# A change to a kernel

A Trainium2 kernel in raw Bass. Each change is traced through the code before it is run; then its result is given, and at the end why.

## The inputs

From the reference program:

~~~python
D_MODEL = 1024
BATCH = 1
SEQ = 256
DEPTH = 2
CHUNK = 64
N_A_LAYERS = DEPTH // 2
N_B_LAYERS = DEPTH - N_A_LAYERS
N_DENSE_LAYERS = (DEPTH + 1) // 2
N_MOE_LAYERS = DEPTH // 2
A_HEADS = 8
A_HEAD_DIM = D_MODEL // A_HEADS
A_WIDTH = A_HEADS * A_HEAD_DIM
A_CONV = 4
A_IN_COLS = 4 * A_WIDTH + 2 * A_HEADS
B_Q_HEADS = 16
B_KV_HEADS = 4
B_HEAD_DIM = 64
B_GROUP = B_Q_HEADS // B_KV_HEADS
WINDOW = 128
WINDOW_CHUNKS = WINDOW // CHUNK
BAND = (WINDOW_CHUNKS + 1) * CHUNK
REL_BUCKETS = 32
REL_MAX_DIST = 128
D_FF = 2816
N_EXPERTS = 8
TOP_K = 2
D_FF_EXPERT = 3584
MOE_BLOCK = 256
EPS = 1e-6
kernel_name = "hybrid_yoco_deltanet_swa_sink_moe"
_drawn_inputs = setup_inputs
def setup_inputs(seed: int = 0) -> dict:
    key = jax.random.key(seed)
    ks = iter(jax.random.split(key, 32))
    f32 = jnp.float32
    def nrm(shape, scale):
        return jax.random.normal(next(ks), shape, f32) * scale
    def gain(shape):
        return 1.0 + nrm(shape, 0.02)
    dt = jnp.exp(jax.random.uniform(next(ks), (N_A_LAYERS, A_HEADS), f32,
                                    math.log(1e-3), math.log(1e-1)))
    return {
        "x": nrm((BATCH, SEQ, D_MODEL), 1.0),
        "attn_norm_w": gain((DEPTH, D_MODEL)),
        "ffn_norm_w": gain((DEPTH, D_MODEL)),
        "a_w_in": nrm((N_A_LAYERS, D_MODEL, A_IN_COLS), D_MODEL ** -0.5),
        "a_conv_w": nrm((N_A_LAYERS, A_CONV, 3 * A_WIDTH), A_CONV ** -0.5),
        "a_a_log": jnp.log(jax.random.uniform(next(ks), (N_A_LAYERS, A_HEADS), f32, 1.0, 16.0)),
        "a_dt_bias": dt + jnp.log(-jnp.expm1(-dt)),
        "a_onorm_w": gain((N_A_LAYERS, A_HEAD_DIM)),
        "a_w_out": nrm((N_A_LAYERS, A_WIDTH, D_MODEL), A_WIDTH ** -0.5),
        "kv_norm_w": gain((D_MODEL,)),
        "w_kv": nrm((D_MODEL, 2 * B_KV_HEADS * B_HEAD_DIM), D_MODEL ** -0.5),
        "b_w_q": nrm((N_B_LAYERS, D_MODEL, B_Q_HEADS * B_HEAD_DIM), D_MODEL ** -0.5),
        "b_sinks": nrm((N_B_LAYERS, B_Q_HEADS), 0.5),
        "b_w_o": nrm((N_B_LAYERS, B_Q_HEADS * B_HEAD_DIM, D_MODEL), (B_Q_HEADS * B_HEAD_DIM) ** -0.5),
        "rel_bias": nrm((REL_BUCKETS, B_Q_HEADS), 0.5),
        "ffn_w_gate": nrm((N_DENSE_LAYERS, D_MODEL, D_FF), D_MODEL ** -0.5),
        "ffn_w_up": nrm((N_DENSE_LAYERS, D_MODEL, D_FF), D_MODEL ** -0.5),
        "ffn_w_down": nrm((N_DENSE_LAYERS, D_FF, D_MODEL), D_FF ** -0.5),
        "moe_router": nrm((N_MOE_LAYERS, D_MODEL, N_EXPERTS), D_MODEL ** -0.5),
        "moe_w_gate": nrm((N_MOE_LAYERS, N_EXPERTS, D_MODEL, D_FF_EXPERT), D_MODEL ** -0.5),
        "moe_w_up": nrm((N_MOE_LAYERS, N_EXPERTS, D_MODEL, D_FF_EXPERT), D_MODEL ** -0.5),
        "moe_w_down": nrm((N_MOE_LAYERS, N_EXPERTS, D_FF_EXPERT, D_MODEL), D_FF_EXPERT ** -0.5),
        "final_norm_w": gain((D_MODEL,)),
    }
def setup_inputs(seed=0):
    import zlib
    import numpy as np
    out = dict(_drawn_inputs(seed))
    spreads = {}
    factors = {'kv_norm_w': 4.477, 'b_sinks': 40.213, 'final_norm_w': 7.971}
    for name, (base, spread) in spreads.items():
        noise = np.random.default_rng([zlib.crc32(name.encode()), seed]).standard_normal(out[name].shape)
        drawn = base * np.exp(spread * noise) if base else spread * noise
        out[name] = __import__('jax').numpy.asarray(drawn.astype(out[name].dtype))
    for name, factor in factors.items():
        out[name] = (out[name] * factor).astype(out[name].dtype)
    return out
~~~

## The kernel

This version passes the check below. Parts that the changes do not touch are left out, as marked.

~~~python
import math
from contextlib import ExitStack
import numpy as np
import concourse.bass as bass
from concourse import mybir
F32 = mybir.dt.float32
F32R = mybir.dt.float32r
I32 = mybir.dt.int32
U32 = mybir.dt.uint32
ALU = mybir.AluOpType
ACT = mybir.ActivationFunctionType
AX = mybir.AxisListType
P = 128
T, D = 256, 1024
NT, KT = T // P, D // P
C = 64
NC = T // C
# ... lines 18 to 25 left out
FF, FS = 2816, 256
E, TOPK = 8, 2
FE, ES = 3584, 512
NF, NE = FF // FS, FE // ES
BLOCK = 128
OVER = TOPK * T // (BLOCK + 1)
ITEMS = E + OVER
EPS = 1e-6
LEVELS = 6
def bucket_table():
    rel = np.arange(RELS) - (2 * C + C - 1)
    nb = BUCKETS // 2
    exact = nb // 2
    dist = np.abs(rel)
    far = np.maximum(dist, 1).astype(np.float32)
    large = exact + (np.log(far / np.float32(exact)) / np.float32(math.log(MAX_DIST / exact))
                     * np.float32(nb - exact)).astype(np.int32)
    large = np.minimum(large, nb - 1)
    return np.where(rel > 0, nb, 0) + np.where(dist < exact, dist, large)
def constants():
    parts, at, off = [], {}, 0
    def add(name, a):
        nonlocal off
        full = np.zeros((P, a.shape[1]), np.float32)
        full[:a.shape[0]] = a
        at[name] = (off, a.shape[1])
        off += a.shape[1]
        parts.append(full)
    r = np.arange(P)
    same = (r[:, None] // C) == (r[None, :] // C)
# ... lines 56 to 61 stand in the diff
    add("upto", same & (r[:, None] <= r[None, :]))
    add("chunk_ones", same)
    for par in range(2):
        add(f"chunk{par}", np.broadcast_to(r[:, None] // C == par, (P, P)))
# ... lines 66 to 68 left out
    add("iota", np.broadcast_to(r[None, :], (P, P)))
# ... lines 70 to 75 left out
    hot = np.zeros((BUCKETS, RELS + 1))
    hot[bucket_table(), np.arange(RELS)] = 1.0
    add("bucket_hot", hot)
    return np.ascontiguousarray(np.concatenate(parts, axis=1).astype(np.float32)), at
class Chain:
    def __init__(self, eng, sem):
        self.eng, self.sem, self.base, self.n = eng, sem, 0, 0
# ... lines 83 to 92 left out
def trunk(nc, ins, consts, cat, out):
    ctx = ExitStack()
    with ctx:
        def sb(name, shape, dt=F32):
            return ctx.enter_context(nc.sbuf_tensor(name, shape, dt))
        def sem(name):
            return ctx.enter_context(nc.semaphore(name))
        slot0 = -(-nc.sbuf_base // 64) * 64
        slot_space = sb("slot_space", [P, 3 * KT * 512 + 16])
        slot = [nc.alloc_sbuf_tensor_at(f"weights{k}", [P, KT * 512], F32, offset=slot0 + 4 * k * KT * 512)
                for k in range(3)]
        h = sb("h", [P, NT, D])
        xt0 = -(-nc.sbuf_base // 64) * 64
        xt_space = sb("xt_space", [P, KT * T + 16])
        xt = nc.alloc_sbuf_tensor_at("xt", [P, KT, T], F32, offset=xt0)
        xn0 = -(-nc.sbuf_base // 64) * 64
        xn_space = sb("xn_space", [P, NT * D + 16])
        xn = nc.alloc_sbuf_tensor_at("xn", [P, NT, D], F32, offset=xn0)
        rows = [sb(f"norm_row{k}", [P, D]) for k in range(2)]
        cst = sb("cst", [P, consts.shape[1]])
        sm = sb("sm", [P, 832])
        router = sb("router", [P, KT, E])
        e_item = sb("e_item", [1, ITEMS + 1], I32)
        n_item = sb("n_item", [1, 1], I32)
        top_idx = sb("top_idx", [P, NT, 8], U32)
        ws0 = -(-nc.sbuf_base // 64) * 64
        ws = nc.alloc_sbuf_tensor_at("ws", [P, 28672], F32, offset=ws0)
        def rounded(name, words, at):
            return nc.alloc_sbuf_tensor_at(name, [P, words], F32R, offset=at)
        whi = [rounded(f"weights_hi{k}", 4096, ws0 + 4 * o_) for k, o_ in enumerate((20480, 16384, 8192))]
        wlo = [rounded(f"weights_lo{k}", 4096, ws0 + 4 * o_) for k, o_ in enumerate((24576, 12288, 4096))]
# ... lines 124 to 126 left out
        x0h = rounded("qkv_x_hi", KT * T, ws0 + 4 * 24064)
        x0l = rounded("qkv_x_lo", KT * T, xn0)
        hTh = rounded("hidden_hi", 512, ws0 + 4 * 1024)
        hTl = rounded("hidden_lo", 512, ws0 + 4 * 1536)
        xth = rounded("x_hi", KT * T, xt0)
        xtl = rounded("x_lo", KT * T, ws0 + 4 * 2048)
# ... lines 133 to 138 stand in the diff
            return cst[:, o:o + n]
        def view(t, off, *dims):
            n = 1
            for d in dims:
                n *= d
            v = t[:, off:off + n]
            if len(dims) == 2:
                return v.rearrange("p (a b) -> p a b", b=dims[1])
            if len(dims) == 3:
                return v.rearrange("p (a b c) -> p a b c", b=dims[1], c=dims[2])
            return v
# ... lines 150 to 154 left out
        d4 = [view(s, 0, 4, D) for s in slot]
        kq = view(ws, 0, 2, H, T)
        vT = view(ws, 4096, H, T)
        conv = view(ws, 6144, 2, T)
        sq = view(ws, 6656, 2, H, T)
# ... lines 160 to 178 left out
        S = view(ws, 27136, H, DH)
# ... lines 180 to 185 left out
        qT2 = view(ws, 2048, PAIRS, T)
        kT2 = view(ws, 4096, KVH, T)
        kN = view(ws, 14336, 2, T)
        vS = view(ws, 5120, NT, T)
        biasR = view(ws, 6144, PAIRS, BAND)
        bias = view(ws, 7680, PAIRS, BAND)
        sc = [view(ws, 9216 + 2048 * k, PAIRS, T) for k in range(2)]
        pT = [view(ws, 13312 + 512 * k, 4, P) for k in range(2)]
        Pm = view(ws, 2048, NT, P)
# ... lines 195 to 200 stand in the diff
        alog = view(sm, 120, 8)
        dtb = view(sm, 128, 8)
        beta = view(sm, 136, NT, 8)
# ... lines 204 to 208 left out
        kbs = view(sm, 280, NU)
        ssq = view(sm, 712, 2, NU)
        rkq = view(sm, 744, 2, NU)
# ... lines 212 to 217 stand in the diff
        sink = view(sm, 344, PAIRS)
        mxa = view(sm, 352, PAIRS)
        den = view(sm, 368, PAIRS)
# ... lines 221 to 229 left out
        wgt = view(sm, 492, NT, 8)
        pos = view(sm, 508, NT, 8)
# ... lines 232 to 236 left out
        ei = view(sm, 566, ITEMS + 1)
        posi = view(sm, 600, NT, ITEMS + 1)
        wi = view(sm, 640, NT, ITEMS + 2)
        posc = view(sm, 690, NT)
# ... lines 241 to 248 left out
        s_ss, s_rstd, s_xn, s_tp = sem("s_ss"), sem("s_rstd"), sem("s_xn"), sem("s_tp")
# ... lines 250 to 252 left out
        s_h = sem("s_h")
# ... lines 254 to 280 left out
            sem(n) for n in ("s_sc", "s_scb", "s_sub", "s_exp", "s_esk", "s_p", "s_pt", "s_pTc", "s_pv", "s_oT2"))
        s_aw = sem("s_aw")
        s_router, s_log, s_gd, s_ge, s_selr, s_posmm, s_items = (
# ... lines 284 to 289 stand in the diff
        s_out = sem("s_out")
        s_first, s_first_f = sem("s_first"), sem("s_first_f")
        PRE = [3, 3, 3]
# ... lines 293 to 302 left out
        moe = Mlp(m_g, m_u, m_t, m_d, m_act, m_hid, m_hT, m_hTl, NF, KT * ES)
# ... lines 304 to 309 left out
        def _(sp):
            sp.dma_start(h[:, :, :], ins["x"][0].rearrange("(t p) d -> p t d", p=P)).then_inc(s_x, 16)
            def load(k, dst, src, free=None, count=0):
                if free is not None:
                    sp.wait_ge(free, count)
                sp.dma_start(dst, src).then_inc(loaded[k], 16)
            sp.wait_ge(s_const, 16)
# ... lines 317 to 326 left out
            df = view(slot[2], 0, 2, D)
            def ffn_gu(k, w, s, free, count):
                load(k, gf[k], w[:, bass.ds(s * FS, FS)].rearrange("(k p) n -> p k n", p=P), free, count)
            def ffn_d(s, free, count):
                load(2, df, wd[bass.ds(s * FS, FS), :].rearrange("(k p) n -> p k n", p=P), free, count)
            ffn_gu(1, wu, 0, s_gate_mm, 4)
            sp.dma_start(first_gate, cols(wg, 0, FS)).then_inc(s_first_f, 16)
# ... lines 334 to 336 left out
            with sp.Fori(2, NF) as s:
# ... lines 338 to 345 left out
            sp.wait_ge(f_g, NF)
            sp.dma_start(view(first_chunk, 0, KT, ES), cols(mg[0], 0, ES)).then_inc(s_first, 16)
            load(0, g8[0], cols(ins["b_w_o"][0], 0, 512), s_vmm2, 1)
            load(1, g8[1], cols(ins["b_w_o"][0], 512, 512), s_qmm, 2)
# ... lines 350 to 355 stand in the diff
            def e_load(i, e, e1, last):
                def gu(k, w, x, f, s):
                    load(k, g8[k], w[bass.ds(x, 1), :, bass.ds(f * ES, ES)].rearrange("e (k p) n -> p (e k) n", p=P),
                         w_lo[k], s * 2 + 2 * NF)
                def dn(f, s):
                    load(2, d4[2],
                         md[bass.ds(e, 1), bass.ds(f * ES, ES), :].rearrange("e (k p) n -> p (e k) n", p=P),
                         w_lo[2], s * 2 + 2 * NF)
                with sp.Fori(2, NE) as f:
                    gu(0, mg, e, f, i * NE + f)
                    gu(1, mu, e, f, i * NE + f)
                    dn(f - 1, i * NE + (f - 1))
                if not last:
                    gu(0, mg, e1, 0, i * NE + NE)
                    gu(1, mu, e1, 0, i * NE + NE)
                dn(NE - 1, i * NE + (NE - 1))
                if not last:
                    gu(0, mg, e1, 1, i * NE + (NE + 1))
                    gu(1, mu, e1, 1, i * NE + (NE + 1))
                    load(2, d4[2],
                         md[bass.ds(e1, 1), 0:ES, :].rearrange("e (k p) n -> p (e k) n", p=P),
                         w_lo[2], i * (2 * NE) + (2 * NE + 2 * NF))
            with sp.Fori(0, n_more) as i:
                e = sp.value_load(e_item[0:1, bass.ds(i, 1)], min_val=0, max_val=E - 1)
                e1 = sp.value_load(e_item[0:1, bass.ds(i + 1, 1)], min_val=0, max_val=E - 1)
                e_load(i, e, e1, False)
            e = sp.value_load(e_item[0:1, bass.ds(n_more, 1)], min_val=0, max_val=E - 1)
            e_load(n_more, e, e, True)
            for t in range(NT):
                sp.wait_ge(s_xn, 2 * 5 + t + 1)
                sp.dma_start(out[0, t * P:(t + 1) * P, :], xn[:, t, :]).then_inc(s_out, 16)
            sp.wait_ge(s_out, 16 * NT)
        @block.gpsimd
        def _(pool):
# ... lines 390 to 398 left out
            half2 = K("minus_half")
            def norm_rstd(k):
                for t in range(NT):
                    pool.wait_ge(s_ss, 2 * k + t + 1)
                    rstd(rs[:, k, t:t + 1], ss[:, k, t:t + 1], half2[:, 0:1], s_rstd, 1.0 / D)
# ... lines 404 to 406 left out
            for c in range(1, 6):
                pool.wait_ge(q_hi, 2 * c)
                w_ = slice(2048, 4096)
                pool.tensor_tensor(qlo[c % 3][:, w_], slot[c % 3][:, w_], qhi[(c + 1) % 2][:, w_].bitcast(F32),
                                   ALU.subtract).then_inc(q_lop, 1)
# ... lines 412 to 415 left out
            pool.tensor_tensor(dbeta, many(K("eye64"), NU), wide(brk, C), ALU.mult).then_inc(s_dbeta, 1)
            pool.wait_ge(s_rkq, 1)
            pool.tensor_tensor(drq, many(K("eye64"), NU), wide(rkq[:, 1, :], C), ALU.mult).then_inc(s_dbeta, 1)
# ... lines 419 to 421 left out
            xg = xn[:, :, :].rearrange("p t (h d) -> p (t h) d", d=DH)
# ... lines 423 to 427 left out
            for k in range(1, 5):
                norm_rstd(k)
                if k == 1:
                    pool.wait_ge(s_browc, 1)
                    pool.dma_start(bias_rows.ap(), view(ws, 18432, RELS + 1)[0:QH, :]).then_inc(s_bdram, 16)
                    pool.wait_ge(s_bdram, 16)
                    for hp in range(2):
# ... lines 435 to 440 stand in the diff
            link = Chain(act, ach)
            names = [ins["attn_norm_w"][0:1, :], ins["ffn_norm_w"][0:1, :], None,
                     ins["attn_norm_w"][1:2, :], ins["ffn_norm_w"][1:2, :], None]
            names[2] = ins["kv_norm_w"].rearrange("(a n) -> a n", a=1)
            names[5] = ins["final_norm_w"].rearrange("(a n) -> a n", a=1)
            def row_load(k):
                if k >= 2:
                    act.wait_ge(s_xn, 2 * (k - 2) + 2)
                act.dma_start(rows[k % 2][:, :], names[k].to_broadcast([P, D])).then_inc(s_row[k % 2], 16)
            def squares(k, h_done=None, base=0, tiles=range(NT)):
                for t in tiles:
                    if h_done is not None:
# ... lines 453 to 456 left out
            def turned(k, groups=range(4)):
                if k not in NATIVE:
                    for g in groups:
                        t, q = divmod(g, 2)
                        act.wait_ge(s_tp, 4 * k + g + 1)
                        act.activation(view(xth, 0, KT, T)[:, 4 * q:4 * q + 4, t * P:(t + 1) * P],
                                       bank[6 + q][:, :].rearrange("p (a b) -> p a b", b=P),
                                       ACT.Copy).then_inc(s_xth, 1)
                    return
                for g in (0, 2):
                    act.wait_ge(s_tp, 4 * k + g + 1)
                    act.activation(xt[:, 0:4, (g // 2) * P:(g // 2 + 1) * P],
                                   bank[6][:, :].rearrange("p (a b) -> p a b", b=P), ACT.Copy).then_inc(s_xta, 1)
            xt_junk = view(ws, 0, D)
# ... lines 471 to 474 left out
            act.dma_start(wtail, w_in[0][:, 4 * D:4 * D + 16].rearrange("(k p) n -> p k n", p=P)).then_inc(s_tlin, 16)
# ... lines 476 to 480 left out
            for t in range(NT):
                act.wait_ge(s_xta, t + 1)
                act.wait_ge(s_xtv, t + 1)
                act.activation(view(x0h, 0, KT, T)[:, :, t * P:(t + 1) * P], xt[:, :, t * P:(t + 1) * P],
                               ACT.Copy).then_inc(s_x0h, 1)
            def q_round(c):
# ... lines 487 to 489 left out
                for j in range(2):
                    w_ = slice(2048 * j, 2048 * j + 2048)
                    act.activation(qhi[(c + 1) % 2][:, w_], slot[c % 3][:, w_], ACT.Copy).then_inc(q_hi, 1)
# ... lines 493 to 502 left out
            act.activation(beta, tail[:, :, 0:8], ACT.Exp, scale=-1.0).then_inc(s_bexp, 1)
# ... lines 504 to 507 left out
            act.activation(nx, nx, ACT.Ln, bias=K("one")).then_inc(s_soft, 1)
# ... lines 509 to 528 left out
            for lv in range(1, LEVELS):
                for g in range(2):
                    n = 2 * lv + g
                    act.wait_ge(s_X, n + 1)
                    act.activation(xs[:, g * 8:(g + 1) * 8, :], bank[g][:, :].rearrange("p (a b) -> p a b", b=C),
                                   ACT.Copy).then_inc(s_xs, 1)
            for g in range(2):
                act.wait_ge(s_wmm, g + 1)
                for par in range(2):
                    act.activation(wT[:, 8 * g:8 * g + 8, par, :], bank[2 + par][:, :].rearrange("p (a b) -> p a b", b=C),
                                   ACT.Copy).then_inc(s_w, 1)
# ... lines 540 to 552 left out
            for g in range(4):
                act.wait_ge(s_otp, g + 1)
                act.activation(xt[:, 4 * (g % 2):4 * (g % 2) + 4, (g // 2) * P:(g // 2 + 1) * P],
                               bank[(5, 7, 0, 1)[g]][:, :].rearrange("p (a b) -> p a b", b=P),
                               ACT.Copy).then_inc(s_ot, 1)
            def w_round(m, k, s, freed=None, count=0):
# ... lines 559 to 563 left out
                for j in range(2):
                    act.activation(whi[k][:, j * n:(j + 1) * n], slot[k][:, j * n:(j + 1) * n],
                                   ACT.Copy).then_inc(w_hi[k], 1)
            w_round(ffn, 1, 0)
            act.wait_ge(s_first_f, 16)
            for j in range(2):
                act.activation(view(whi[0], 1024 * j, 4, FS), first_gate[:, 4 * j:4 * j + 4, :],
                               ACT.Copy).then_inc(w_hi[0], 1)
# ... lines 572 to 581 left out
            def hid_round(m, s):
                act.wait_ge(m.t, s + 1)
                act.activation(hTh[:, :], bank[2][:, :], ACT.Copy).then_inc(m.hT, 1)
            def rounds(m, s, extra=None, more=True, down=True):
                silu(m, s)
                hid_round(m, s - 1)
                if more:
                    w_round(m, 0, s + 1, m.g, s + 1)
                    w_round(m, 1, s + 1, m.u, s + 1)
                if extra is not None:
                    extra()
                if down:
                    w_round(m, 2, s, m.d, s)
# ... lines 595 to 603 left out
            squares(2, s_h, 4)
# ... lines 605 to 607 left out
            act.activation(kN.rearrange("p a b -> p (a b)"), bank[0][:, :], ACT.Copy).then_inc(s_kT, 1)
            kT4 = kT2.rearrange("p (j par) t -> p j par t", par=2)
            own, other = (view(bank[b], 0, 2, T) for b in (0, 1))
            for par in range(2):
                act.activation(kT4[par * C:par * C + C, :, par, :], own[par * C:par * C + C, :, :], ACT.Copy)
            act.wait_ge(s_kmm, 2)
            for par in range(2):
                a = act.activation(kT4[C - par * C:P - par * C, :, par, :], other[C - par * C:P - par * C, :, :],
                                   ACT.Copy)
# ... lines 617 to 620 left out
            for g in range(4):
                act.wait_ge(s_qmm, g + 1)
                act.activation(qT2[:, 2 * g:2 * g + 2, :], bank[3 + g % 2][:, :].rearrange("p (a b) -> p a b", b=T),
                               ACT.Copy, scale=HD ** -0.5).then_inc(s_qT, 1)
# ... lines 625 to 630 left out
            for n in range(NC):
                for g in range(PAIRS // 2):
# ... lines 633 to 640 left out
                    if nk == 1 or w == P:
                        act.activation(dst[0:w, 0:2 * nk, :], src[0:w, 0:2 * nk, :], ACT.Copy).then_inc(s_pTc, 2)
                    else:
                        act.activation(dst[:, 0:2, :], src[:, 0:2, :], ACT.Copy).then_inc(s_pTc, 1)
                        act.activation(dst[0:w, 2:4, :], src[0:w, 2:4, :], ACT.Copy).then_inc(s_pTc, 1)
            act.wait_ge(s_first, 16)
            for j in range(2):
                w_ = slice(2048 * j, 2048 * j + 2048)
                act.activation(whi[0][:, w_], first_chunk[:, w_], ACT.Copy).then_inc(w_hi[0], 1)
            squares(4, s_h, 8)
            turned(4)
            w_round(moe, 1, 0)
            act.wait_ge(s_gd, 1)
            act.activation(gt[:, :, 1], gt[:, :, 1], ACT.Exp).then_inc(s_ge, 1)
            def gathered(n):
# ... lines 656 to 671 stand in the diff
                if not last:
                    rounds(moe, s0 + NE, extra=lambda: out_half(i))
            gathered(0)
            silu(moe, 0, True)
            w_round(moe, 0, 1, m_g, 1)
            w_round(moe, 1, 1, m_u, 1)
            w_round(moe, 2, 0)
            act.wait_ge(s_items, 1)
            n_more = act.value_load(n_item[0:1, 0:1], min_val=E - 1, max_val=ITEMS - 1)
            with act.Fori(0, n_more) as i:
                e_pass(i, False)
# ... lines 683 to 690 stand in the diff
            link = Chain(dve, vch)
            def norm_x(k, t):
                if t == 0:
                    dve.wait_ge(s_row[k % 2], 16 * (k // 2 + 1))
                dve.wait_ge(s_rstd, 2 * k + t + 1)
                dve.scalar_tensor_tensor(out=xn[:, t, :], in0=h[:, t, :], scalar=rs[:, k, t:t + 1],
                                         in1=rows[k % 2][:, :], op0=ALU.mult, op1=ALU.mult).then_inc(s_xn, 1)
# ... lines 698 to 710 left out
            def convolve(ct):
# ... lines 712 to 715 left out
                link(dve.tensor_scalar(dst, src[:, 0:T], cw[:, 72 + ct:73 + ct], None, ALU.mult))
                for sh in range(1, CONV):
                    w = (CONV - 1 - sh) * 24 + ct
                    i_ = dve.scalar_tensor_tensor(out=dst[:, sh:T], in0=src[:, 0:T - sh], scalar=cw[:, w:w + 1],
                                                  in1=dst[:, sh:T], op0=ALU.mult, op1=ALU.add)
# ... lines 721 to 724 left out
                if ct == 0:
                    for t in range(NT):
                        dve.wait_ge(s_x0h, t + 1)
                        v = lambda x: view(x, 0, KT, T)[:, :, t * P:(t + 1) * P]
                        dve.tensor_tensor(v(x0l), xt[:, :, t * P:(t + 1) * P], v(x0h).bitcast(F32),
                                          ALU.subtract).then_inc(s_x0l, 1)
                if ct % 4 == 0 and ct < 20:
                    c = ct // 4 + 1
                    dve.wait_ge(q_hi, 2 * c - 1)
                    dve.tensor_tensor(qlo[c % 3][:, 0:2048], slot[c % 3][:, 0:2048],
                                      qhi[(c + 1) % 2][:, 0:2048].bitcast(F32), ALU.subtract).then_inc(q_lo, 1)
# ... lines 736 to 755 left out
            dve.tensor_tensor(lgtri, many(K("tri"), NU), wide(lgf, C), ALU.mult).then_inc(s_lgtri, 1)
# ... lines 757 to 802 left out
            for lv in range(LEVELS):
                for g in range(2):
# ... lines 805 to 807 left out
                    dve.tensor_tensor(um[:, us, :], U[:, us, :], many(K(f"level{lv}"), 8), ALU.mult).then_inc(s_um, 1)
                if lv == 0:
                    dve.wait_ge(s_um, 2)
                for g in range(2):
                    us = slice(8 * g, 8 * g + 8)
                    if lv == 0:
                        link(dve.tensor_tensor(tT[:, us, :], eye, um[:, us, :], ALU.subtract))
                        dve.wait_ge(s_X, g + 1)
                        dve.tensor_tensor(tm[:, us, :], eye, bank[g][:, :].rearrange("p (a b) -> p a b", b=C),
                                          ALU.subtract).then_inc(s_T, 1)
                    else:
# ... lines 819 to 824 left out
                        dve.tensor_tensor(t_, t_, half_cols(bank[[4, 6][g]][:, :].rearrange("p (a b) -> p a b", b=C),
                                                            lv, 1), ALU.subtract).then_inc(s_T, 1)
# ... lines 827 to 842 left out
            for n in range(NC):
# ... lines 844 to 848 left out
                for q in range(2):
                    dve.tensor_tensor(vnew[r, 4 * q:4 * q + 4, :], u[r, t * H + 4 * q:t * H + 4 * q + 4, :],
                                      bank[q][r, :].rearrange("p (a b) -> p a b", b=DH), ALU.subtract).then_inc(s_v, 1)
# ... lines 852 to 876 left out
            def add_h(t, sem_in, base, banks, first):
                for q in range(2):
                    dve.wait_ge(sem_in, base + 2 * t + q + 1)
                    hs = h[:, t, q * 512:q * 512 + 512]
                    dve.tensor_tensor(hs, hs, bank[banks[2 * t + q]][:, :], ALU.add).then_inc(s_h, 1)
                dve.wait_ge(s_h, first + 2 * t + 2)
            def w_rest(m, k, s):
                n = m.cols // 2
                for j in range(2):
                    dve.wait_ge(w_hi[k], s * 2 + (2 * m.first + j + 1))
                    c = slice(j * n, j * n + n)
                    dve.tensor_tensor(wlo[k][:, c], slot[k][:, c], whi[k][:, c].bitcast(F32),
                                      ALU.subtract).then_inc(w_lo[k], 1)
            def x_rest(t):
                for q in range(2):
                    dve.wait_ge(s_xth, 2 * t + q + 1)
                    v = lambda x: view(x, 0, KT, T)[:, 4 * q:4 * q + 4, t * P:(t + 1) * P]
                    dve.tensor_tensor(v(xtl), bank[6 + q][:, :].rearrange("p (a b) -> p a b", b=P),
                                      v(xth).bitcast(F32), ALU.subtract).then_inc(s_xtl, 1)
            w_rest(ffn, 1, 0)
            for j in range(2):
                dve.wait_ge(w_hi[0], j + 1)
                dve.tensor_tensor(view(wlo[0], 1024 * j, 4, FS), first_gate[:, 4 * j:4 * j + 4, :],
                                  view(whi[0], 1024 * j, 4, FS).bitcast(F32), ALU.subtract).then_inc(w_lo[0], 1)
# ... lines 901 to 912 left out
            def hid_rest(m, s):
                dve.wait_ge(m.hT, s + 1)
                dve.tensor_tensor(hTl[:, :], bank[2][:, :], hTh[:, :].bitcast(F32), ALU.subtract).then_inc(m.hTl, 1)
            def rests(m, s, extra=None, more=True, down=True):
                hid_rest(m, s - 1)
                if more:
                    w_rest(m, 0, s + 1)
                hidden(m, s)
                if more:
                    w_rest(m, 1, s + 1)
                if extra is not None:
                    extra()
                if down:
                    w_rest(m, 2, s)
# ... lines 927 to 932 left out
            rests(ffn, NF - 1, more=False, down=False)
# ... lines 934 to 954 left out
            for n in range(NC):
# ... lines 956 to 973 left out
                link(dve.tensor_tensor(esk, sink, mxa, ALU.subtract))
                dve.tensor_tensor(s_[:, :, k0:k1], s_[:, :, k0:k1], wide(mxa, L), ALU.subtract).then_inc(s_sub, 1)
# ... lines 976 to 983 left out
            heads_out(NC - 1)
            link(dve.memset(ei, 0.0))
            link(dve.memset(posi, -1.0))
# ... lines 987 to 994 stand in the diff
                dve.tensor_tensor(wlo[0][:, w_], first_chunk[:, w_], whi[0][:, w_].bitcast(F32),
                                  ALU.subtract).then_inc(w_lo[0], 1)
            for t in range(NT):
# ... lines 998 to 1000 left out
            w_rest(moe, 1, 0)
# ... lines 1002 to 1007 left out
            dve.tensor_tensor(gt[:, :, 1], top8[:, :, 1], top8[:, :, 0], ALU.subtract).then_inc(s_gd, 1)
# ... lines 1009 to 1012 left out
            io8 = many(K("iota")[:, 0:8], NT)
# ... lines 1014 to 1018 left out
            link(dve.tensor_tensor(wgt, oh1, oh2, ALU.add))
            dve.wait_ge(s_posmm, 1)
            link(dve.scalar_tensor_tensor(out=pos, in0=view(bank[4], 0, NT, 8), scalar=1.0, in1=sel,
                                          op0=ALU.add, op1=ALU.mult))
# ... lines 1023 to 1032 stand in the diff
                    c = slice(q * 512, (q + 1) * 512)
                    dve.tensor_tensor(xel[:, c], bank[5 + q][:, :], xeh[:, c].bitcast(F32),
# ... lines 1035 to 1064 stand in the diff
            for k in range(1, 8):
                link(dve.tensor_tensor(rank[:, k:k + 1], rank[:, k - 1:k], over[:, k - 1:k], ALU.add))
            link(dve.tensor_copy(ei[:, 0:8], K("iota")[:, 0:8]))
            link(dve.tensor_copy(posi[:, :, 0:8], pos))
            link(dve.tensor_copy(wi[:, :, 1:9], wgt))
            for k in range(OVER):
                link(dve.tensor_scalar(ohk, rank, float(k), None, ALU.is_equal))
                link(dve.tensor_tensor(ohk, ohk, over, ALU.mult))
                link(dve.tensor_tensor(cntx, ohk, K("iota")[:, 0:8], ALU.mult))
                link(dve.tensor_reduce(ei[:, 8 + k:9 + k], cntx, AX.X, ALU.add))
                link(dve.tensor_tensor(tmp8, pos, many(ohk, NT), ALU.mult))
                link(dve.tensor_reduce(posi[:, :, 8 + k], tmp8, AX.X, ALU.add))
                link(dve.tensor_tensor(tmp8, wgt, many(ohk, NT), ALU.mult))
                link(dve.tensor_reduce(wi[:, :, 9 + k], tmp8, AX.X, ALU.add))
            link(dve.tensor_scalar(posi[:, :, 8:8 + OVER], posi[:, :, 8:8 + OVER], float(-BLOCK), None, ALU.add))
            link(dve.tensor_copy(e_item[0:1, :], ei[0:1, :]))
            link(dve.tensor_scalar(nover, nover, float(E - 1), None, ALU.add))
            dve.tensor_copy(n_item[0:1, :], nover[0:1, :]).then_inc(s_items, 1)
            dve.wait_ge(s_items, 1)
            n_more = dve.value_load(n_item[0:1, 0:1], min_val=E - 1, max_val=ITEMS - 1)
            w_rest(moe, 0, 1)
            hidden(moe, 0, True)
            w_rest(moe, 1, 1)
            w_rest(moe, 2, 0)
            with dve.Fori(0, n_more) as i:
                link.loop(i, 2)
                e_pass(i, False)
            link.end(n_more)
# ... lines 1093 to 1102 stand in the diff
            ident = K("ident")
            def turn(k, tiles=range(NT)):
                for t in tiles:
                    pe.wait_ge(s_xn, 2 * k + t + 1)
                    for q in range(2):
# ... lines 1108 to 1111 left out
                        for j in range(4):
                            kt = 4 * q + j
                            m = pe.transpose(bank[6 + q][:, j * P:(j + 1) * P], xn[:, t, kt * P:(kt + 1) * P], ident)
# ... lines 1115 to 1125 left out
            pe.transpose(bank[7][:, 0:96], convrow[0:96, :], ident[0:96, 0:96]).then_inc(s_cwt, 1)
            tail = view(bank[5], 0, NT, 16)
            pe.wait_ge(s_tlin, 16)
            for t in range(NT):
                for kt in range(KT):
                    m = pe.matmul(tail[:, t, :], xt[:, kt, t * P:(t + 1) * P], wtail[:, kt, :],
                                  start=kt == 0, stop=kt == KT - 1)
# ... lines 1133 to 1137 left out
            def qkv(c):
# ... lines 1139 to 1144 left out
                for j in range(4):
# ... lines 1146 to 1149 left out
                    for kt in range(KT):
                        dst, first, last = bank[ct % 2][:, 0:T], kt == 0, kt == KT - 1
                        if c:
                            wh, wl = view(qhi[(c + 1) % 2], 0, KT, 512), view(qlo[c % 3], 0, KT, 512)
                            m = product(dst, wh[:, kt, col], wl[:, kt, col], view(x0h, 0, KT, T)[:, kt, :],
                                        view(x0l, 0, KT, T)[:, kt, :], first, last)
# ... lines 1156 to 1325 left out
            def project(t, slots, counts, banks, done, halves=range(2)):
                for q in halves:
                    pe.wait_ge(loaded[slots[q]], 16 * counts[q])
# ... lines 1329 to 1353 left out
            def f_proj(k, s, done, free):
                pe.wait_ge(w_lo[k], s * 2 + 2)
                pe.wait_ge(free, s)
# ... lines 1357 to 1382 left out
            pe.wait_ge(s_h, 4)
# ... lines 1384 to 1454 left out
            def values(n):
# ... lines 1456 to 1460 left out
                for g in range(4):
# ... lines 1462 to 1464 left out
                    for kk in range(nk):
                        rows_ = w if kk == nk - 1 else P
                        for j in range(2):
                            m = pe.transpose(bank[6 + m_ % 2][0:rows_, (2 * kk + j) * P:(2 * kk + j + 1) * P],
                                             sc[n % 2][:, 2 * g + j, kk * P:kk * P + rows_], ident)
# ... lines 1470 to 1500 left out
            for t in range(NT):
                for kt in range(KT):
                    m = pe.matmul(bank[3][:, t * E:(t + 1) * E], xt[:, kt, t * P:(t + 1) * P], router[:, kt, :],
                                  start=kt == 0, stop=kt == KT - 1)
            m.then_inc(s_log, 1)
            pe.wait_ge(s_selr, 1)
            pe.matmul(bank[4][:, 0:8], K("before"), sel[:, 0, :], start=True, stop=True)
            pe.matmul(bank[4][:, 8:16], K("ones"), sel[:, 0, :], start=True, stop=False)
# ... lines 1509 to 1515 stand in the diff
                        for t in range(NT):
# ... lines 1517 to 1533 stand in the diff
            eh, el = view(xeh, 0, KT, P), view(xel, 0, KT, P)
            def e_proj(k, s, done, free=None):
                if free is not None:
                    pe.wait_ge(free, s)
                wh, wl = view(whi[k], 0, KT, ES), view(wlo[k], 0, KT, ES)
                for kt in range(KT):
                    if kt % 4 == 0:
                        pe.wait_ge(w_lo[k], s * 2 + (2 * NF + kt // 4 + 1))
                    m = product(bank[k][:, :], eh[:, kt, :], el[:, kt, :], wh[:, kt, :], wl[:, kt, :],
                                kt == 0, kt == KT - 1)
                m.then_inc(done, 1)
            def e_turn(s):
                pe.wait_ge(m_hid, s + 1)
                for j in range(4):
                    m = pe.transpose(bank[2][:, j * P:(j + 1) * P], hid[:, j * P:(j + 1) * P], ident)
                m.then_inc(m_t, 1)
            def e_down(s, start, stop):
                pe.wait_ge(m_hTl, s + 1)
                wh, wl = view(whi[2], 0, 4, D), view(wlo[2], 0, 4, D)
# ... lines 1553 to 1560 left out
            def e_step(s, between=None, start=False, stop=False):
                e_proj(0, s, m_g, m_act)
                e_turn(s - 1)
                e_proj(1, s, m_u, m_hid)
                if between is not None:
                    between()
                e_down(s - 1, start, stop)
# ... lines 1568 to 1585 stand in the diff
                else:
# ... lines 1587 to 1593 stand in the diff
            pe.wait_ge(s_items, 1)
            n_more = pe.value_load(n_item[0:1, 0:1], min_val=E - 1, max_val=ITEMS - 1)
            with pe.Fori(0, n_more) as i:
# ... lines 1597 to 1603 stand in the diff
    nc = bacc.Bacc("TRN2", target_bir_lowering=False, num_devices=1)
    arrays, aps = {}, {}
    for n, a in inputs.items():
        a = np.ascontiguousarray(a)
        arrays["in_" + n] = a
        aps[n] = nc.dram_tensor("in_" + n, a.shape, mybir.dt.from_np(a.dtype), kind="ExternalInput").ap()
    table, at = constants()
    arrays["in_consts"] = table
    consts = nc.dram_tensor("in_consts", table.shape, F32, kind="ExternalInput").ap()
    out = nc.dram_tensor("out", (1, T, D), F32, kind="ExternalOutput").ap()
    trunk(nc, aps, consts, at, out)
    return run(nc, [arrays], core_ids=[0]).results[0]["out"]
~~~

## The check

Each version is built for the chip and then run in the instruction-level simulator with its race detector on. The run must end, and the outputs must be finite and agree with the reference within bounds. A version can fail by a data race, a semaphore race, a deadlock, NaN or inf, wrong values, a read of memory that it has not written, or a refusal by the build. The simulator fills memory that was never written with NaN and refuses most reads of bytes that still belong to an earlier tile.

## Change 1, to the kernel above

~~~diff
--- before.py
+++ after.py
@@ -56,6 +56,8 @@
     j, i = (r % C)[:, None], np.arange(C)[None, :]
     add("ident", np.eye(P))
     add("one", np.ones((P, 1)))
+    add("token", r[:, None] + np.array([[-T, P - T]]))
+    add("spare_row", T + r[:, None])
     add("minus_half", np.full((P, 2 * NU), -0.5))
     add("ones", np.ones((P, P)))
     add("later", same & (r[:, None] > r[None, :]))
@@ -133,6 +135,9 @@
         xeh = rounded("expert_x_hi", KT * P, xt0)
         xel = rounded("expert_x_lo", KT * P, xt0 + 4 * KT * P)
         bank = [ctx.enter_context(nc.psum_tensor(f"bank{k}", [P, 512], F32)) for k in range(8)]
+        slot_row = [sb(f"slot_row{k}", [P, 1], U32) for k in range(2)]
+        xn_rows = nc.dram_tensor("xn_rows", (T + P, D), F32, kind="Internal").ap()
+        h_rows = nc.dram_tensor("h_rows", (T + P, D), F32, kind="Internal").ap()
         bias_rows = nc.dram_tensor("bias_rows", (QH, RELS + 1), F32, kind="Internal")
         def K(name):
             o, n = cat[name]
@@ -195,6 +200,8 @@
         PT = view(ws, 2304, T)
         ye = view(ws, 2560, D)
         sel = view(ws, 3584, NT, E)
+        slot_rhs = view(ws, 3600, NT, 2)
+        xg_e = xn[:, 0, :]
         ss = view(sm, 0, 6, NT)
         rs = view(sm, 12, 6, NT)
         cw = view(sm, 24, CONV * 24)
@@ -212,6 +219,7 @@
         brk = view(sm, 776, NU)
         kds = view(sm, 792, NU)
         egq = view(sm, 808, NU)
+        w_next, w_now = view(sm, 824, 1), view(sm, 825, 1)
         sso = view(sm, 296, NU)
         rso = view(sm, 312, NU)
         sinkrow = view(sm, 328, QH)
@@ -284,6 +292,8 @@
             sem(n) for n in ("s_router", "s_log", "s_gd", "s_ge", "s_selr", "s_posmm", "s_items"))
         m_P, m_gath, m_X, m_Pt, m_PT = (sem(n) for n in ("m_P", "m_gath", "m_X", "m_Pt", "m_PT"))
         m_Xl = sem("m_Xl")
+        s_rows, m_slot, m_next, m_now = (sem(n) for n in ("s_rows", "m_slot", "m_next", "m_now"))
+        m_rows, m_added, s_hback = (sem(n) for n in ("m_rows", "m_added", "s_hback"))
         m_g, m_u, m_t, m_d = (sem(n) for n in ("m_g", "m_u", "m_t", "m_d"))
         m_hTl = sem("m_hTl")
         m_act, m_hid, m_hT, m_y, m_sc, m_h = (sem(n) for n in ("m_act", "m_hid", "m_hT", "m_y", "m_sc", "m_h"))
@@ -350,6 +360,14 @@
             load(2, d4[2], md[0][0:ES, :].rearrange("(k p) n -> p k n", p=P), s_qmm, 4)
             load(0, g8[0], cols(mg[0], ES, ES), s_aw, 3)
             load(1, g8[1], cols(mu[0], 0, ES), s_aw, 4)
+            for t in range(NT):
+                sp.wait_ge(s_h, 8 + 2 * t + 2)
+                sp.dma_start(h_rows[t * P:(t + 1) * P, :], h[:, t, :]).then_inc(s_rows, 16)
+            sp.dma_start(h_rows[T:T + P, :], h[:, 0, :]).then_inc(s_rows, 16)
+            for t in range(NT):
+                sp.wait_ge(s_xn, 2 * 4 + t + 1)
+                sp.dma_start(xn_rows[t * P:(t + 1) * P, :], xn[:, t, :]).then_inc(s_rows, 16)
+            sp.dma_start(xn_rows[T:T + P, :], xn[:, 0, :]).then_inc(s_rows, 16)
             load(1, g8[1], cols(mu[0], ES, ES), w_lo[1], 2 * NF + 2)
             sp.wait_ge(s_items, 1)
             n_more = sp.value_load(n_item[0:1, 0:1], min_val=E - 1, max_val=ITEMS - 1)
@@ -435,6 +453,24 @@
                         pool.dma_start(biasR[hp * C:(hp + 1) * C, :, :],
                                        bass.AP(tensor=bias_rows, offset=hp * (RELS + 1),
                                                ap=[[1, C], [2 * (RELS + 1), PAIRS], [1, BAND]])).then_inc(s_bR, 16)
+            pool.memset(w_now, 0.0).then_inc(m_added, 16)
+            pool.wait_ge(s_items, 1)
+            n_more = pool.value_load(n_item[0:1, 0:1], min_val=E - 1, max_val=ITEMS - 1)
+            with pool.Fori(0, n_more) as i:
+                pool.wait_ge(s_rows, 16 * 6)
+                pool.wait_ge(m_next, i * 2 + 4)
+                pool.indirect_dma_start(out=xg_e, out_offset=None, in_=xn_rows[:, :],
+                                        in_offset=bass.IndirectOffsetOnAxis(ap=slot_row[0][:, 0:1], axis=0),
+                                        compute_op=ALU.bypass).then_inc(m_rows, 16)
+                pool.wait_ge(m_y, i * 2 + 2)
+                pool.wait_ge(m_now, i + 1)
+                pool.wait_ge(s_rows, 16 * 6)
+                pool.indirect_dma_start(out=h_rows[:, :],
+                                        out_offset=bass.IndirectOffsetOnAxis(ap=slot_row[1][:, 0:1], axis=0),
+                                        in_=ye, in_offset=None, compute_op=ALU.add).then_inc(m_added, 16)
+            pool.wait_ge(m_added, n_more * 16 + 16)
+            pool.wait_ge(s_rows, 16 * 6)
+            pool.dma_start(h[:, :, :], h_rows[0:T, :].rearrange("(t p) d -> p t d", p=P)).then_inc(s_hback, 16)
             norm_rstd(5)
         @block.scalar
         def _(act):
@@ -656,16 +692,21 @@
                 for q in range(2):
                     act.wait_ge(m_gath, n * 2 + (q + 1))
                     act.activation(xeh[:, q * 512:(q + 1) * 512], bank[5 + q][:, :], ACT.Copy).then_inc(m_X, 1)
-            def turned_back(i):
-                act.wait_ge(m_Pt, i + 1)
+            def turned_back():
+                act.wait_ge(m_Pt, 1)
                 act.activation(PT, bank[7][:, 0:T], ACT.Copy).then_inc(m_PT, 1)
-            def out_half(i):
+            def out_half(i, last=False):
                 act.wait_ge(m_d, i * NE + NE)
-                act.activation(ye[:, 0:512], bank[3][:, :], ACT.Copy).then_inc(m_y, 1)
+                act.wait_ge(m_added, i * 16 + 16)
+                if last:
+                    act.activation(ye[:, 0:512], bank[3][:, :], ACT.Copy).then_inc(m_y, 1)
+                else:
+                    act.wait_ge(m_now, i + 1)
+                    act.activation(ye[:, 0:512], bank[3][:, :], ACT.Copy, scale=w_now).then_inc(m_y, 1)
             def e_pass(i, last):
                 s0 = i * NE
                 rounds(moe, s0 + 1)
-                rounds(moe, s0 + 2, extra=lambda: turned_back(i))
+                rounds(moe, s0 + 2, extra=turned_back if last else None)
                 with act.Fori(3, NE - 1) as f:
                     rounds(moe, s0 + f)
                 rounds(moe, s0 + (NE - 1), extra=None if last else lambda: gathered(i + 1), more=not last, down=not last)
@@ -683,8 +724,8 @@
             e_pass(n_more, True)
             hid_round(moe, n_more * NE + (NE - 1))
             w_round(moe, 2, n_more * NE + (NE - 1), m_d, n_more * NE + (NE - 1))
-            out_half(n_more)
-            act.wait_ge(m_h, n_more * 4 + 8)
+            out_half(n_more, True)
+            act.wait_ge(m_h, 4)
             squares(5)
         @block.vector
         def _(dve):
@@ -987,8 +1028,6 @@
             link(dve.memset(wi, 0.0))
             link(dve.memset(rank, 0.0))
             link(dve.memset(wcur, 0.0))
-            dve.memset(ye, 0.0).then_inc(m_y, 2)
-            dve.memset(PT, 0.0).then_inc(m_PT, 1)
             for j in range(2):
                 dve.wait_ge(w_hi[0], 2 * NF + j + 1)
                 w_ = slice(2048 * j, 2048 * j + 2048)
@@ -1023,10 +1062,25 @@
             link(dve.tensor_scalar(pos, pos, -1.0, None, ALU.add))
             for t in range(NT):
                 dve.tensor_scalar(Pm[:, t, :], K("iota"), pos[:, t, 0:1], None, ALU.is_equal).then_inc(m_P, 1)
+            dve.tensor_tensor(slot_rhs[:, :, 0], K("token"), pos[:, :, 0], ALU.subtract).then_inc(m_P, 1)
+            dve.tensor_copy(slot_rhs[:, :, 1], wgt[:, :, 0]).then_inc(m_P, 1)
             def one_hot(n):
+                dve.wait_ge(m_slot, n)
                 link(dve.tensor_copy(posc, posi[:, :, bass.ds(n, 1)].rearrange("p a b -> p (a b)")))
                 for t in range(NT):
                     dve.tensor_scalar(Pm[:, t, :], K("iota"), posc[:, t:t + 1], None, ALU.is_equal).then_inc(m_P, 1)
+                dve.tensor_tensor(slot_rhs[:, :, 0], K("token"), posc, ALU.subtract).then_inc(m_P, 1)
+                dve.tensor_copy(slot_rhs[:, :, 1:2], wi[:, :, bass.ds(n + 1, 1)]).then_inc(m_P, 1)
+            def slots(n):
+                dve.wait_ge(m_slot, n + 1)
+                dve.tensor_tensor(slot_row[0][:, 0:1], bank[7][:, 0:1], K("spare_row"), ALU.add).then_inc(m_next, 1)
+                dve.tensor_copy(w_next, bank[7][:, 1:2]).then_inc(m_next, 1)
+            def advance(i):
+                dve.wait_ge(m_added, i * 16 + 16)
+                dve.wait_ge(m_next, i * 2 + 2)
+                link(dve.tensor_copy(slot_row[1][:, 0:1], slot_row[0][:, 0:1]))
+                dve.tensor_copy(w_now, w_next).then_inc(m_now, 1)
+                dve.wait_ge(m_now, i + 1)
             def gathered(n):
                 for q in range(2):
                     dve.wait_ge(m_X, n * 2 + (q + 1))
@@ -1035,30 +1089,35 @@
                                       ALU.subtract).then_inc(m_Xl, 1)
             def scattered(n, half_):
                 if half_ == 0:
+                    dve.wait_ge(s_hback, 16)
                     link(dve.tensor_copy(wcur, wi[:, :, bass.ds(n, 1)].rearrange("p a b -> p (a b)")))
                 for t in range(NT):
                     q = 2 * half_ + t
-                    dve.wait_ge(m_sc, n * 4 + (q + 1))
+                    dve.wait_ge(m_sc, q + 1)
                     hs = h[:, t, half_ * 512:half_ * 512 + 512]
                     dve.scalar_tensor_tensor(out=hs, in0=bank[5 + q % 2][:, :], scalar=wcur[:, t:t + 1], in1=hs,
                                              op0=ALU.mult, op1=ALU.add).then_inc(m_h, 1)
-            def out_half(i):
+            def out_half(i, last=False):
                 dve.wait_ge(m_d, i * NE + NE)
-                dve.tensor_copy(ye[:, 512:D], bank[4][:, :]).then_inc(m_y, 1)
+                if last:
+                    dve.wait_ge(m_added, i * 16 + 16)
+                    dve.tensor_copy(ye[:, 512:D], bank[4][:, :]).then_inc(m_y, 1)
+                else:
+                    dve.tensor_scalar(ye[:, 512:D], bank[4][:, :], w_now, None, ALU.mult).then_inc(m_y, 1)
             def e_pass(i, last):
                 s0 = i * NE
                 def second():
-                    scattered(i, 1)
-                    dve.wait_ge(m_Pt, i + 1)
-                    one_hot(i + 1)
-                rests(moe, s0 + 1, extra=lambda: scattered(i, 0))
-                rests(moe, s0 + 2, extra=second)
+                    advance(i)
+                    slots(i + 1)
+                rests(moe, s0 + 1, extra=None if last else lambda: one_hot(i + 1))
+                rests(moe, s0 + 2, extra=None if last else second)
                 with dve.Fori(3, NE - 1) as f:
                     rests(moe, s0 + f)
                 rests(moe, s0 + (NE - 1), extra=None if last else lambda: gathered(i + 1), more=not last, down=not last)
                 if not last:
                     rests(moe, s0 + NE, extra=lambda: out_half(i))
             gathered(0)
+            slots(0)
             link(dve.tensor_copy(cnt, bank[4][:, 16:24]))
             link(dve.tensor_scalar(over, cnt, float(BLOCK), None, ALU.is_gt))
             link(dve.tensor_reduce(nover, over, AX.X, ALU.add))
@@ -1093,10 +1152,10 @@
             e_pass(n_more, True)
             hid_rest(moe, n_more * NE + (NE - 1))
             w_rest(moe, 2, n_more * NE + (NE - 1))
-            out_half(n_more)
+            out_half(n_more, True)
             for half_ in range(2):
                 scattered(n_more + 1, half_)
-            dve.wait_ge(m_h, n_more * 4 + 8)
+            dve.wait_ge(m_h, 4)
             norm_xn(5)
         @block.tensor
         def _(pe):
@@ -1509,7 +1568,7 @@
             pe.matmul(bank[4][:, 8:16], K("before"), sel[:, 1, :], start=False, stop=True)
             pe.matmul(bank[4][:, 16:24], K("ones"), sel[:, 0, :], start=True, stop=False)
             pe.matmul(bank[4][:, 16:24], K("ones"), sel[:, 1, :], start=False, stop=True).then_inc(s_posmm, 1)
-            def gather(n):
+            def first_gather():
                 for q in range(2):
                     for j in range(4):
                         kt = 4 * q + j
@@ -1517,17 +1576,32 @@
                             m = pe.matmul(bank[5 + q][:, j * P:(j + 1) * P], xn[:, t, kt * P:(kt + 1) * P],
                                           Pm[:, t, :], start=t == 0, stop=t == NT - 1)
                     m.then_inc(m_gath, 1)
-            def scatter(n, half_):
+            def slots(n, free=None):
+                pe.wait_ge(m_P, n * 4 + 4)
+                if free is not None:
+                    pe.wait_ge(m_next, free)
+                for t in range(NT):
+                    m = pe.matmul(bank[7][:, 0:2], Pm[:, t, :], slot_rhs[:, t, :], start=t == 0, stop=t == NT - 1)
+                m.then_inc(m_slot, 1)
+            def turn_rows(i):
+                pe.wait_ge(m_rows, i * 16 + 16)
+                for q in range(2):
+                    for j in range(4):
+                        kt = 4 * q + j
+                        m = pe.transpose(bank[5 + q][:, j * P:(j + 1) * P], xg_e[:, kt * P:(kt + 1) * P], ident)
+                    m.then_inc(m_gath, 1)
+            def scatter(i, half_):
                 if half_ == 0:
-                    pe.wait_ge(m_PT, n + 1)
-                    pe.wait_ge(m_y, n * 2 + 2)
+                    pe.wait_ge(m_PT, 1)
+                    pe.wait_ge(m_y, i * 2 + 2)
                 for t in range(NT):
                     q = 2 * half_ + t
                     if half_:
-                        pe.wait_ge(m_h, n * 4 + (q - 1))
+                        pe.wait_ge(m_h, q - 1)
                     pe.matmul(bank[5 + q % 2][:, :], PT[:, t * P:(t + 1) * P], ye[:, half_ * 512:(half_ + 1) * 512],
                               start=True, stop=True).then_inc(m_sc, 1)
             def turn_back(i):
+                pe.wait_ge(m_next, i * 2 + 2)
                 for t in range(NT):
                     m = pe.transpose(bank[7][:, t * P:(t + 1) * P], Pm[:, t, :], ident)
                 m.then_inc(m_Pt, 1)
@@ -1568,18 +1642,15 @@
             def e_pass(i, last):
                 s0 = i * NE
                 def second():
-                    scatter(i, 1)
-                    turn_back(i)
-                def ahead():
-                    for t in range(NT):
-                        pe.wait_ge(m_P, i * 2 + (NT + t + 1))
-                    pe.wait_ge(m_h, i * 4 + 4)
-                    gather(i + 1)
-                e_step(s0 + 1, lambda: scatter(i, 0), start=True)
+                    if last:
+                        turn_back(i)
+                    else:
+                        slots(i + 1, i * 2 + 2)
+                e_step(s0 + 1, start=True)
                 e_step(s0 + 2, second)
                 with pe.Fori(3, NE - 1) as f:
                     e_step(s0 + f)
-                e_step(s0 + (NE - 1), None if last else ahead)
+                e_step(s0 + (NE - 1), None if last else lambda: turn_rows(i))
                 if last:
                     e_turn(s0 + (NE - 1))
                     e_down(s0 + (NE - 1), False, True)
@@ -1587,7 +1658,8 @@
                     pe.wait_ge(m_Xl, i * 2 + 4)
                     e_step(s0 + NE, stop=True)
             pe.wait_ge(m_P, 2)
-            gather(0)
+            first_gather()
+            slots(0)
             pe.wait_ge(m_Xl, 2)
             e_proj(0, 0, m_g)
             e_proj(1, 0, m_u)
@@ -1597,7 +1669,7 @@
                 e_pass(i, False)
             e_pass(n_more, True)
             for half_ in range(2):
-                scatter(n_more + 1, half_)
+                scatter(n_more, half_)
 def kernel(**inputs):
     import concourse.bacc as bacc
     from concourse.bass_utils import run_bass_kernel_spmd as run
~~~

### Trace

1. The diff in order.
 - `constants`: adds `token` (2 columns) and `spare_row` (1), so `cst` grows 12 bytes per partition.
 - Allocation: `slot_row[0..1]` ([P,1] U32), and DRAM `xn_rows`, `h_rows` of 384 x 1024.
 - Views: `slot_rhs` at ws 3600..3603, `xg_e = xn[:, 0, :]`, `w_next`/`w_now` at sm 824/825.
 - Semaphores: `s_rows, m_slot, m_next, m_now, m_rows, m_added, s_hback`.
 - SP: six DMAs copy h and xn to DRAM.
 - Pool: memset of `w_now`, a gather/scatter loop, then h read back.
 - ACT: `turned_back` only in the last pass; `out_half` scales by `w_now`.
 - DVE: the `ye` and `PT` memsets go; `slot_rhs`, `slots` and `advance` arrive; `scattered` moves to the end.
 - PE: `gather` becomes `first_gather`; `slots` and `turn_rows` arrive; `scatter` runs once, after the loop.

2. Index arithmetic. `token` for tile t, row r is r + 128t - 256. A token in slot s has pos = s, so the one-hot matmul yields r + 128t - 256 - s. Adding `spare_row` = 256 + s gives r + 128t. An empty slot yields 256 + s, at most 383, inside 384 rows. Unselected tokens have a zero `Pm` row. Indices within one scatter are distinct, as the Trainium skill's DMA page demands for accumulate. Values are small integers.

3. Weights. Item n sits in wi column n+1 (`wi[:, :, 1:9] = wgt`). `one_hot(n)` reads `bass.ds(n + 1, 1)`, and item 0 reads `wgt[:, :, 0]`. The final `scattered(n_more + 1, ..)` reads column n_more+1. With ITEMS = 8+3 = 11, n_more is at most 10 and the column at most 11, inside width 13. Empty slots get weight 0.

4. `m_P`. Item 0 gives 2 from `Pm` and 2 from `slot_rhs`, 4 in all; each `one_hot` adds 4. PE waits 2 before `first_gather` and n*4+4 in `slots(n)`: 4, 8, 12. All increments come from DVE in order. May `one_hot(1)` overwrite `Pm` while PE reads it? It waits `m_slot >= 1`, and `slots(0)` follows `first_gather` on PE, where matmuls complete in order.

5. `slot_row[0]`. `slots(0)` brings `m_next` to 2. In pass 0, `advance(0)` waits `m_added` 16 (the memset) and `m_next` 2, copies to `slot_row[1]` and `w_now`, then waits `m_now` 1. `slots(1)` then writes, `m_next` = 4, and Pool's gather 0 waits `i * 2 + 4` = 4. Could `slots(2)` overwrite offsets still being read by gather 0? It needs `m_slot` 3 from PE's `slots(2)`, which follows `turn_rows(0)` and its `m_rows >= 16`. A middle trip i=3 has the same form: gather 3 waits 10, and `slots(4)` raises it to 10.

6. `slot_row[1]`, `w_now`, `ye`. Scatter i adds 16, so `m_added` is 16(i+1) before scatter i. `advance(i)` waits i*16+16, so scatter i-1 has landed. ACT's `out_half(i)` has the same wait plus `m_now >= i+1`; DVE's follows its own `advance(i)`. `m_y` is 2i+2 after both halves. ACT cannot run an item ahead and fill that count, because its wait needs scatter i-1 complete.

7. `m_added` mixes a Pool memset increment of 16 with DMA increments. The Trainium skill's DMA page advises a dedicated semaphore that is 0 at first DMA use. Can the first DMA partly satisfy the wait for 16? Scatter 0 waits `m_now` 1, which needs `advance(0)` past that wait. ACT's wait for 16 on item 0 also precedes scatter 0, through `m_y`. Values are ordered. Whether a builder objects to the mix is not shown.

8. SP. `s_h` reaches 12 after attention, and the waits are 10 and 12; `s_xn` waits are 9 and 10. Six DMAs give 96, equal to `16 * 6`, so only the full total is used. The loads for attention output and the first moe gate/up chunks were issued earlier, so no printed dependency loops back to SP.

9. `xg_e` writes xn tile 0. PE's `first_gather` read it before `slots(1)`, and gather 0 waits for `m_next` 4; the SP reads close by `s_rows` 96. Gather i+1 waits for `slots(i+2)`, behind `turn_rows(i)` on PE. Banks 5 and 6: their last readers are `gathered(i)`, covered by PE's `m_Xl` wait. The transposed layout [d, slot] equals the old gather's.

10. Bank 7. `slots(i+1)` waits `m_next >= 2i+2`, so DVE's reads are done. `turn_back(n_more)` waits 2*n_more+2, both reads of `slots(n_more)`. Its increments `m_Pt` to 1, ACT writes PT, `m_PT` 1, and PE `scatter` waits 1. Removing the memset of PT leaves the copy covering all 256 columns. `ye` is written in full by both halves before any read.

11. Links. `link.loop(i, 2)` expects two per trip: `one_hot`'s copy and `advance`'s copy. The old body also had two (`wcur`, `posc`), so the count holds.

12. Tail. Pool waits `m_added` 16*n_more+16, loads h, `s_hback` 16. DVE waits for it before `scattered`. `m_sc` 1..4; PE waits `m_h` 1 and 2 before reusing banks 5 and 6; ACT waits 4 in total. Old i-scaled counts are gone everywhere printed.

13. Placement of `slot_row`. `xt_space` and `xn_space` reserve bytes for tensors placed at an address, but no printed line reserves space for `ws`, placed at the rounded `nc.sbuf_base`. Do `sb("slot_row..")` bytes fall in ws[0:16]? If `alloc_sbuf_tensor_at` leaves the base alone, they start in the alignment gap below `ws0` or inside `ws`, where experts' scratch may lie; that would be a race. Printed columns mod 16 sum to 1+2+1 = 4, or 16 bytes; `e_item`, `n_item` and `top_idx` add 48+4+64 = 116. Unpadded, the base is 4 mod 64, a 60-byte gap that holds both 4-byte tensors; padded to 32, no gap. Lines 124 to 126, the unseen constants and the allocator's padding decide, so this stays open.

14. Operand legality. `slots` adds a PSUM and an SBUF input with U32 output on DVE; `w_now` is a [P,1] fp32 scalar; both indirect DMAs are on Pool, and accumulate is an SWDGE feature. sm has 832 words, and 824/825 lie past `egq` if NU is 16.

15. Weighing. No printed count or order fails. The riskiest new access is the accumulate into `h_rows` with `slot_row[1]`, closed by `advance`'s `dve.wait_ge(m_added, i * 16 + 16)`. The open doubt is `slot_row` aliasing `ws`, which would first appear as a data race. The forecast leans to a pass, with that doubt priced in.

Verdict before the run: it passes the check (chance of passing: 64 in 100).

### Result

The version failed with a data race.

~~~text
RaceCondition: Single-core race (core 0)
WRITE(ws_54) without proper synchronization with prior op WRITE(slot_row0) which is DVE instruction #449, but this WRITE is only synchronized with DVE instructions through #448.
Prior Instruction I-2065 : DVE TensorTensor wait:S[m_slot]>=1 out=[dt.uint32@slot_row0_set:[[1, 128], [1, 1]]] in=[dt.float32@bank7_set:[[512, 128], [1, 1]], dt.float32@cst_set+131:[[2276, 128], [1, 1]]] op=AluOpType.add  update:S[m_next]++1
Current Instruction I-894 : ACT Activation wait:S[m_g]>=1 out=[dt.float32@ws_54_set:[[28672, 128], [1, 512]]] in=[dt.float32@bank0_set:[[512, 128], [1, 512]], 0, 1, 0] func=ActivationFunctionType.Silu  update:S[m_act]++1
~~~

## Trying a fix

Step 13 holds the fault: `slot_row` is allocated after the unreserved `ws`. DVE #449, `slots(0)`, writes `slot_row0`; ACT I-894, after `m_g` 1, writes 512 words of `ws_54`, synchronized through #448 only. Both tensors need bytes below `ws0`; a wait would leave the bytes shared.

~~~diff
--- before.py
+++ after.py
@@ -118,4 +118,5 @@
         n_item = sb("n_item", [1, 1], I32)
         top_idx = sb("top_idx", [P, NT, 8], U32)
+        slot_row = [sb(f"slot_row{k}", [P, 1], U32) for k in range(2)]
         ws0 = -(-nc.sbuf_base // 64) * 64
         ws = nc.alloc_sbuf_tensor_at("ws", [P, 28672], F32, offset=ws0)
@@ -136,5 +137,4 @@
         xel = rounded("expert_x_lo", KT * P, xt0 + 4 * KT * P)
         bank = [ctx.enter_context(nc.psum_tensor(f"bank{k}", [P, 512], F32)) for k in range(8)]
-        slot_row = [sb(f"slot_row{k}", [P, 1], U32) for k in range(2)]
         xn_rows = nc.dram_tensor("xn_rows", (T + P, D), F32, kind="Internal").ap()
         h_rows = nc.dram_tensor("h_rows", (T + P, D), F32, kind="Internal").ap()
~~~

With both `slot_row` tensors allocated before `ws0` is computed, `ws` starts past them and the two writes touch different bytes. No semaphore count changes. The printed allocations sum to about 209,600 bytes per partition, so a shift of 64 or 128 bytes should fit in 208 KiB unless left-out lines take much more. The run stopped near the first item, so the gather, accumulate and tail remain untested; their printed counts and orders agree. Chance of passing: 80 in 100.

The patched version stopped with an error in the simulator.

~~~text
RuntimeError: Attempt to update semaphore #237 m_added in software dma but it must start at 0 and instead its value is 16
~~~

### A second try, on top of the first

The first fault is gone: the run got past the `slot_row0` race, and a second fault that it hid now shows. The message says that `m_added`, semaphore 237, holds 16 where a software DMA needs it to start at 0. `pool.memset(w_now, 0.0).then_inc(m_added, 16)` supplies the 16; Pool's `indirect_dma_start` into `h_rows` is the first DMA on `m_added`. Step 7 left that mix open. The memset is not needed: `advance(0)` writes `w_now`, and ACT and DVE read it only after that. So the memset goes, and each of the four waits on `m_added` drops its extra 16: after scatters 0 to i-1 the count is 16*i. `m_rows`, `s_rows` and `s_hback` are raised by DMAs alone, so none repeats the slip.

~~~diff
--- before.py
+++ after.py
@@ -454,5 +454,4 @@
                                        bass.AP(tensor=bias_rows, offset=hp * (RELS + 1),
                                                ap=[[1, C], [2 * (RELS + 1), PAIRS], [1, BAND]])).then_inc(s_bR, 16)
-            pool.memset(w_now, 0.0).then_inc(m_added, 16)
             pool.wait_ge(s_items, 1)
             n_more = pool.value_load(n_item[0:1, 0:1], min_val=E - 1, max_val=ITEMS - 1)
@@ -469,5 +468,5 @@
                                         out_offset=bass.IndirectOffsetOnAxis(ap=slot_row[1][:, 0:1], axis=0),
                                         in_=ye, in_offset=None, compute_op=ALU.add).then_inc(m_added, 16)
-            pool.wait_ge(m_added, n_more * 16 + 16)
+            pool.wait_ge(m_added, n_more * 16)
             pool.wait_ge(s_rows, 16 * 6)
             pool.dma_start(h[:, :, :], h_rows[0:T, :].rearrange("(t p) d -> p t d", p=P)).then_inc(s_hback, 16)
@@ -698,5 +697,5 @@
             def out_half(i, last=False):
                 act.wait_ge(m_d, i * NE + NE)
-                act.wait_ge(m_added, i * 16 + 16)
+                act.wait_ge(m_added, i * 16)
                 if last:
                     act.activation(ye[:, 0:512], bank[3][:, :], ACT.Copy).then_inc(m_y, 1)
@@ -1077,5 +1076,5 @@
                 dve.tensor_copy(w_next, bank[7][:, 1:2]).then_inc(m_next, 1)
             def advance(i):
-                dve.wait_ge(m_added, i * 16 + 16)
+                dve.wait_ge(m_added, i * 16)
                 dve.wait_ge(m_next, i * 2 + 2)
                 link(dve.tensor_copy(slot_row[1][:, 0:1], slot_row[0][:, 0:1]))
@@ -1101,5 +1100,5 @@
                 dve.wait_ge(m_d, i * NE + NE)
                 if last:
-                    dve.wait_ge(m_added, i * 16 + 16)
+                    dve.wait_ge(m_added, i * 16)
                     dve.tensor_copy(ye[:, 512:D], bank[4][:, :]).then_inc(m_y, 1)
                 else:
~~~

`m_added` is now 0 at its first software DMA, and scatters alone raise it. The waits in trip 0 ask for 0 and pass; later ones still require scatter i-1 to have landed, and scatter i stays behind them through `m_now` and `m_y`. The first write of `w_now` has no earlier access to meet. What remains untested is the accumulate, the later trips and the tail, where another hidden fault may stand; their printed counts agree. Chance of passing: 77 in 100.

The patched version passed the check.

The pass confirms both moves together: the first run of the patched allocation reached the second fault, and the last run met neither (not on a chip). The patch cures; it gives up only the zeroing of `w_now`. "Both tensors need bytes below `ws0`" is too narrow: bytes anywhere outside `ws` would do. That `w_now` "has no earlier access to meet" rests partly on left-out lines. No other printed line repeats either fault.

## Why change 1 failed

A tensor placed with `alloc_sbuf_tensor_at` reserves nothing, so a later `sb` can take its bytes. The code's idiom shows it: `slot_space`, `xt_space` and `xn_space` back placed tensors, and no printed line backs `ws`. Before the change every printed `sb` allocation preceded `ws0`.

The second rule is in the Trainium skill's DMA page: a DMA's semaphore must be 0 at its first DMA use. A correct order of values does not replace it. Before the change there was no `m_added`.

A chip would be harmed by the shared bytes. The engines run independently, and even ordered writes would leave Silu output where the indirect DMAs expect row numbers: later steps call the same `silu`, whose own lines are left out, before and between the reads. The resulting wrong or out-of-range rows were not run on a chip.

The trace in hindsight. Step 13 asked the right question, "Do `sb("slot_row..")` bytes fall in ws[0:16]?", then left it open, and step 15 forecast a pass over it. It weighed an alignment gap that would hold both tensors against a padding that leaves no gap. No printed line states the padding that `sb` applies, so the gap could not settle it. The sharper test was whether every `sb` call precedes `ws0`; the change adds one that follows it.

Step 7 met the second fault and passed over it. It read the rule as one that the skill page "advises", showed that "Values are ordered", and left "Whether a builder objects to the mix" open. The order of values was right, but the rule asks for a semaphore at 0 when the first DMA uses it, and the memset had already raised `m_added` to 16. The build accepted the mix; the simulator refused it.

Step 15's "No printed count or order fails" was therefore wrong about a start value. It also did not compare `slots(0)` with the Silu of item 0: PE's `pe.wait_ge(m_Xl, 2)` covers DVE through `gathered(0)`, and `slots(0)` comes after that.

To carry over. When a change adds an allocation to a kernel that also places tensors at explicit addresses, check that its bytes lie outside every placed tensor, either because it is allocated before that tensor's address is computed or because the tensor's space is reserved first; an alignment gap that might hold it is no reason to close the question. When a change adds a semaphore for a software DMA, check that it is 0 at its first software DMA, even where the order of its values is sound.
